# A change to a kernel

A Trainium2 kernel in Tile. Each change is traced through the code before it is run; then its result is given, and at the end why.

## The inputs

From the reference program:

~~~python
D_MODEL = 2048
BATCH = 1
SEQ = 512
DEPTH = 2
GRID_W = 64
CTX_LEN = 256
EPS = 1e-6
ROPE_BASE = 10000.0
CHUNK = 64
Q_BLOCK = 128
RET_HEADS = 4
RET_HD = 128
D_RET = RET_HEADS * RET_HD
GDN_HEADS = 4
GDN_HD = 128
D_GDN = GDN_HEADS * GDN_HD
GDN_CONV = 5
MLA_HEADS = 8
MLA_NOPE = 128
MLA_ROPE = 64
MLA_VD = 128
MLA_Q_RANK = 768
MLA_KV_RANK = 512
D_MLA = MLA_HEADS * MLA_VD
MLA_SCALE = (MLA_NOPE + MLA_ROPE) ** -0.5
D_MIX = D_RET + D_GDN + D_MLA
IN_SPLITS = (D_RET, D_RET, D_RET, D_RET,
             D_GDN, D_GDN, D_GDN, D_GDN, 2 * GDN_HEADS, 2 * GDN_HEADS,
             MLA_Q_RANK, MLA_KV_RANK, MLA_ROPE, D_MLA)
D_IN = sum(IN_SPLITS)
kernel_name = 'hybrid_ret_gdn_mla_prefix_dit'
_drawn_inputs = setup_inputs
def setup_inputs(seed: int = 0) -> dict:
    key = jax.random.key(seed)
    ks = jax.random.split(key, 20)
    f32 = jnp.float32
    def normal(k, shape, scale):
        return jax.random.normal(k, shape, f32) * scale
    def gain(k, shape):
        return 1.0 + 0.02 * jax.random.normal(k, shape, f32)
    base_decay = jnp.log(1.0 - 2.0 ** (-5.0 - jnp.arange(RET_HEADS, dtype=f32)))
    ret_log_decay = base_decay * jnp.exp(0.1 * jax.random.normal(ks[8], (DEPTH, 2, RET_HEADS), f32))
    dt = jnp.exp(jax.random.uniform(ks[10], (DEPTH, 2, GDN_HEADS), f32, math.log(1e-3), math.log(1e-1)))
    gdn_dt_bias = dt + jnp.log(-jnp.expm1(-dt))
    gdn_a_log = jnp.log(jax.random.uniform(ks[11], (DEPTH, 2, GDN_HEADS), f32, 1.0, 16.0))
    return {
        'x': normal(ks[0], (BATCH, SEQ, D_MODEL), 1.0),
        'c': normal(ks[1], (BATCH, D_MODEL), 1.0),
        'ctx': normal(ks[2], (BATCH, CTX_LEN, D_MODEL), 1.0),
        'c_ctx': normal(ks[3], (D_MODEL,), 1.0),
        'ada_w': normal(ks[4], (DEPTH, D_MODEL, 3 * D_MODEL), 0.5 * D_MODEL ** -0.5),
        'ada_b': normal(ks[5], (DEPTH, 3 * D_MODEL), 0.02),
        'norm_w': gain(ks[6], (DEPTH, D_MODEL)),
        'w_in': normal(ks[7], (DEPTH, D_MODEL, D_IN), D_MODEL ** -0.5),
        'ret_log_decay': ret_log_decay,
        'ret_norm_w': gain(ks[9], (DEPTH, RET_HD)),
        'gdn_conv_w': normal(ks[12], (DEPTH, GDN_CONV, 3 * D_GDN), GDN_CONV ** -0.5),
        'gdn_a_log': gdn_a_log,
        'gdn_dt_bias': gdn_dt_bias,
        'gdn_norm_w': gain(ks[13], (DEPTH, GDN_HD)),
        'mla_q_norm_w': gain(ks[14], (DEPTH, MLA_Q_RANK)),
        'mla_w_qb': normal(ks[15], (DEPTH, MLA_Q_RANK, MLA_HEADS * (MLA_NOPE + MLA_ROPE)), MLA_Q_RANK ** -0.5),
        'mla_kv_norm_w': gain(ks[16], (DEPTH, MLA_KV_RANK)),
        'mla_w_kvb': normal(ks[17], (DEPTH, MLA_KV_RANK, MLA_HEADS * (MLA_NOPE + MLA_VD)), MLA_KV_RANK ** -0.5),
        'w_out': normal(ks[18], (DEPTH, D_MIX, D_MODEL), D_MIX ** -0.5),
        'final_norm_w': gain(ks[19], (D_MODEL,)),
    }
def setup_inputs(seed=0):
    import zlib
    import numpy as np
    out = dict(_drawn_inputs(seed))
    spreads = {}
    factors = {'ada_b': 2.975,
     'norm_w': 8.0,
     'ret_norm_w': 8.0,
     'gdn_norm_w': 8.0,
     'mla_q_norm_w': 8.0,
     'mla_w_qb': 4.093,
     'mla_kv_norm_w': 8.0,
     'final_norm_w': 2.916}
    for name, (base, spread) in spreads.items():
        noise = np.random.default_rng([zlib.crc32(name.encode()), seed]).standard_normal(out[name].shape)
        drawn = base * np.exp(spread * noise) if base else spread * noise
        out[name] = __import__('jax').numpy.asarray(drawn.astype(out[name].dtype))
    for name, factor in factors.items():
        out[name] = (out[name] * factor).astype(out[name].dtype)
    return out
~~~

## The kernel

This version passes the check below. Parts that the changes do not touch are left out, as marked.

~~~python
import math
from contextlib import ExitStack
import numpy as np
import concourse.bass as bass
import concourse.tile as tile
from concourse import mybir
from concourse._compat import with_exitstack
F32 = mybir.dt.float32
F32R = mybir.dt.float32r
F16 = mybir.dt.float16
AF = mybir.ActivationFunctionType
ALU = mybir.AluOpType
# ... lines 13 to 15 left out
P = 128
DM = 2048
NL = 512
NX = 256
NT = NL + NX
DEPTH = 2
KD = DM // P
EPS = 1e-6
GRID_W = 64
ROPE_BASE = 10000.0
HD = 128
C_RET = 0
C_GDN = 2048
C_AB = 4096
C_CQ = 4112
C_CKV = 4880
C_KR = 5392
C_MG = 5456
NCH = 6
NLEV = 7
LOW = 20000
def _rope_tables(dim):
    rows = NL // GRID_W
    row = np.repeat(np.arange(rows), GRID_W).astype(np.float32)
    col = np.tile(np.arange(GRID_W), rows).astype(np.float32)
    q = dim // 4
# ... lines 42 to 78 stand in the diff
    blocks.append(sel)
    cst = np.concatenate(blocks, axis=1).astype(np.float32)
# ... lines 81 to 88 left out
    rope = np.concatenate([cos_r, sin_r], axis=1).astype(np.float32)
    ropem = np.concatenate([np.tile(cos_m, (2, 1)), np.tile(sin_m, (2, 1))], axis=1).astype(np.float32)
# ... lines 91 to 101 left out
):
    nc = tc.nc
    V, S, G, T = nc.vector, nc.scalar, nc.gpsimd, nc.tensor
    dma = nc.sync.dma_start
# ... lines 106 to 111 stand in the diff
        return ps.tile([P, 512], F32, name=name, tag="z", bufs=3)
    def pm(name="m"):
        return ps.tile([P, 1024], F32, name=name, tag="m", bufs=2)
    def pc(name="ch"):
# ... lines 116 to 130 stand in the diff
    V.memset(one1, 1.0)
    ident16 = const.tile([P, P], F16, name="ident16")
    V.tensor_copy(ident16, ident)
# ... lines 134 to 176 stand in the diff
        raw = wp.tile([P, 8, P], F32, name="raw", tag="raw", bufs=2)
        for ap, c0, ncol in segs:
            dma(out=raw[:, :n, c0:c0 + ncol],
                in_=ap[k0 * P:(k0 + n) * P].rearrange("(k p) c -> p k c", p=P))
        out_ = []
        for q0 in range(0, n, 4):
            q = min(4, n - q0)
            wh = wp.tile([P, 4, P], F32R, name="wh", tag="wh", bufs=3)
            wl = wp.tile([P, 4, P], F32R, name="wl", tag="wl", bufs=3)
            split(wh[:, :q, :m], wl[:, :q, :m], raw[:, q0:q0 + q, :m])
            out_ += [(wh[:, j, :m], wl[:, j, :m]) for j in range(q)]
        return out_
    def pmm(ws, xs, k0, nk, m, zl, zc):
        for j, (wh, wl) in enumerate(ws):
            k = k0 + j
            xh, xl = xs[k]
            for w, xx, first, last in ((wh, xh, True, False), (wh, xl, False, False), (wl, xh, False, True)):
                st, sp = first and k == 0, last and k == nk - 1
                T.matmul(zl[:m], lhsT=w, rhs=xx[:, NX:], start=st, stop=sp)
                if zc is not None:
                    T.matmul(zc[:m, :NX], lhsT=w, rhs=xx[:, :NX], start=st, stop=sp)
    def proj(segs, xs, m, need_ctx, ticks=False):
        nk = len(xs)
        zl = pz("zl")
        zc = pz("zc") if need_ctx else None
        for k0 in range(0, nk, 8):
            n = min(8, nk - k0)
            pmm(load_w(segs, k0, n, m), xs, k0, nk, m, zl, zc)
# ... lines 205 to 220 stand in the diff
            S.activation(out=dst[:m, 0:NX], in_=zc[:m, :NX], func=AF.Copy, scale=scale)
    def rsqrt(v, y, t):
        S.activation(out=y, in_=v, func=AF.Ln)
        S.activation(out=y, in_=y, func=AF.Exp, scale=-0.5)
        S.activation(out=t, in_=y, func=AF.Square)
        V.tensor_tensor(out=t, in0=t, in1=v, op=ALU.mult)
        V.tensor_scalar(out=t, in0=t, scalar1=-0.5, scalar2=1.5, op0=ALU.mult, op1=ALU.add)
        V.tensor_tensor(out=v, in0=y, in1=t, op=ALU.mult)
    def colsum(sq, lo):
        m = pm("ss")
        T.matmul(m[:, :NL], lhsT=ones, rhs=sq[:, NX:NT], start=True, stop=True)
# ... lines 232 to 238 stand in the diff
            V.tensor_scalar(out=v[:, :NX], in0=m[:, NL:NT], scalar1=inv, scalar2=EPS, op0=ALU.mult, op1=ALU.add)
        rsqrt(v[:, lo:NT], y[:, lo:NT], t[:, lo:NT])
        return v
    def sigmoid(e, src):
        S.activation(out=e, in_=src, func=AF.Abs)
        S.activation(out=e, in_=e, func=AF.Exp, scale=-1.0)
        S.activation(out=e, in_=e, func=AF.Ln, bias=one1[:e.shape[0]])
        V.scalar_tensor_tensor(out=e, in0=src, scalar=0.0, in1=e, op0=ALU.min, op1=ALU.subtract)
        S.activation(out=e, in_=e, func=AF.Exp)
    def silu_mul(dst, src, e):
        sigmoid(e, src)
        V.tensor_tensor(out=dst, in0=src, in1=e, op=ALU.mult)
    gate_d = [[dr.tile([P, NT], F32, name=f"gate_d{l}_{j}") for j in range(16)] for l in range(DEPTH)]
    mix_d = [[dr.tile([P, NT], F32, name=f"mix_d{l}_{j}") for j in range(16)] for l in range(DEPTH)]
    x_d = [[dr.tile([P, NT], F32, name=f"x_d{l}_{j}") for j in range(KD)] for l in range(DEPTH)]
    cq_d = [[dr.tile([P, NT], F32, name=f"cq_d{l}_{j}") for j in range(10)] for l in range(DEPTH)]
    rs_d = [[dr.tile([P, NT], F32, name=f"rs_d{l}_{j}") for j in range(2)] for l in range(DEPTH)]
    kr_d = [dr.tile([64, NT], F32, name=f"kr_d{l}") for l in range(DEPTH)]
    cs32 = const.tile([P, KD, 32], F32, name="cs32")
# ... lines 258 to 268 stand in the diff
            T.matmul(q[:, 2 * j:2 * j + 2], lhsT=e[:, j * P:(j + 1) * P], rhs=sel, start=True, stop=True)
        V.tensor_tensor(out=ada_t[l][:, n0:n0 + n, :],
                        in0=q[:, :2 * n].rearrange("p (a b) -> p a b", b=2),
                        in1=par[l, 0][:, n0:n0 + n].unsqueeze(2).to_broadcast([P, n, 2]), op=ALU.add)
        if 16 <= n0 < 32:
            k0 = n0 - 16
            V.tensor_scalar(out=s1[l][:, k0:k0 + n, :], in0=ada_t[l][:, n0:n0 + n, :],
                            scalar1=1.0, scalar2=None, op0=ALU.add)
            V.tensor_tensor(out=s1[l][:, k0:k0 + n, :], in0=s1[l][:, k0:k0 + n, :],
                            in1=par[l, 0][:, 48 + k0:48 + k0 + n].unsqueeze(2).to_broadcast([P, n, 2]), op=ALU.mult)
# ... lines 279 to 292 stand in the diff
        dma(out=raw, in_=ada_w[l, qd * 512:(qd + 1) * 512, s * 256:(s + 1) * 256].rearrange("(k p) c -> p k c", p=P))
        z = pz("ada")
        for g in range(4):
# ... lines 296 to 326 stand in the diff
        hh, hl = lslot(f"hh{k}"), lslot(f"hl{k}")
# ... lines 328 to 385 stand in the diff
                zl, zc = proj_in(l, (c0), hs, lo_ctx)
                z, e = ev("gz"), ev("ge")
# ... lines 388 to 391 left out
            accs = {}
            def latent(c0, j, need_ctx):
                kind = 0 if j < 6 else 1
                zl, zc = proj_in(l, (c0), hs, need_ctx)
                e = ev("ce")
# ... lines 397 to 415 stand in the diff
                dma(out=g[:, lo:NT], in_=gate_d[l][j][:, lo:])
                V.tensor_tensor(out=o[:, lo:], in0=o[:, lo:], in1=g[:, lo:NT], op=ALU.mult)
                dma(out=mix_d[l][j][:, lo:], in_=o[:, lo:])
            def kr_ab():
                zl, zc = proj_in(l, C_KR, hs, True)
# ... lines 421 to 466 left out
            def conv_in(dst, c0, grp, need_ctx):
# ... lines 468 to 482 left out
                e = mk("ce")
                silu_mul(dst[:, lo:NT], y[:, lo:NT], e[:, lo:NT])
# ... lines 485 to 491 stand in the diff
                g, be, gcol, egl, ekd, nbe = gs
                qT = pt("qT")
                qlo = NX if last else 0
# ... lines 495 to 513 left out
                for d in range(2):
# ... lines 515 to 534 left out
                    m = pm("qkp")
                    for n in qch:
# ... lines 537 to 543 stand in the diff
                        T.matmul(m[:, sl], lhsT=kT[:, sl], rhs=kT[:, sl], start=True, stop=True)
                    for n in range(NCH):
# ... lines 546 to 585 left out
                    for _ in range(2):
                        m = pm("rp")
# ... lines 588 to 594 stand in the diff
                            sl = slice(n * P, (n + 1) * P)
                            T.matmul(m[:, sl], lhsT=X[:, sl], rhs=R[:, sl], start=True, stop=True)
# ... lines 597 to 601 left out
                    for n in order:
                        sl = slice(n * P, (n + 1) * P)
                        p_ = pc("chain")
                        if St is None:
# ... lines 606 to 626 stand in the diff
                                V.scalar_tensor_tensor(out=S2, in0=St, scalar=egl[:, n, cl:cl + 1],
                                                       in1=p_[:, 2 * P:3 * P], op0=ALU.mult, op1=ALU.add)
# ... lines 629 to 639 left out
            def ret_head(h):
                qlo = NX if last else 0
                pq = []
                for which in range(2):
                    need = which == 1 or not last
                    lo = 0 if need else NX
# ... lines 646 to 657 stand in the diff
                    split(hi[:, lo:], lo_[:, lo:], z[:, lo:])
                    pq.append((hi, lo_))
                (qh, ql), (kh, kl) = pq
                zl, zc = proj_in(l, (C_RET + 1024 + h * P), hs, True)
# ... lines 662 to 664 left out
                for n in range(NCH):
                    T.transpose(m[:, n * P:(n + 1) * P], z[:, n * P:(n + 1) * P], ident)
                vh, vl = pt("vh", F32R), pt("vl", F32R)
# ... lines 668 to 674 stand in the diff
                    V.tensor_scalar(out=tb[:, o:o + 448], in0=dl[:, :448], scalar1=0.0, scalar2=la, op0=ALU.max, op1=ALU.mult)
# ... lines 676 to 718 left out
            fill = [lambda j=j: gate(C_RET + 1536 + j * P, j) for j in range(4)]
# ... lines 720 to 749 stand in the diff
            for j in range(10):
                kind = 0 if j < 6 else 1
# ... lines 752 to 756 left out
                hi, lo_ = lslot("ch"), lslot("cl")
                split(hi[:, lo:], lo_[:, lo:], t[:, lo:])
# ... lines 759 to 775 stand in the diff
            ropes = {}
            def up(h):
                if h % 2 == 0:
                    segs = [(wq[:, (h + e) * 192 + 128:(h + e) * 192 + 192], 64 * e, 64) for e in range(2)]
                    zl, zc = proj(segs, cq, P, not last)
# ... lines 781 to 788 stand in the diff
                for seg, xs, need in ((wq[:, h * 192:h * 192 + P], cq, not last), (wkv[:, h * 256:h * 256 + P], ckv, True),
                                      (wkv[:, h * 256 + P:h * 256 + 2 * P], ckv, True)):
                    zl, zc = proj([(seg, 0, P)], xs, P, need)
# ... lines 792 to 815 left out
            def softmax(src, dst):
                mx, sm_, rc = sm("mx", [P, 1]), sm("sm_", [P, 1]), sm("rc", [P, 1])
                V.tensor_reduce(out=mx, in_=src, op=ALU.max, axis=AX.X)
                V.tensor_scalar(out=mx, in0=mx, scalar1=-SC, scalar2=None, op0=ALU.mult)
                S.activation(out=dst, in_=src, func=AF.Exp, bias=mx, scale=SC, accum_out=sm_)
                V.reciprocal(rc, sm_)
# ... lines 822 to 835 stand in the diff
                for j in range(NCH):
                    so = 512 + j * P if j < 2 else (j - 2) * P
# ... lines 838 to 845 stand in the diff
                        T.matmul(acc, lhsT=a[:, sl], rhs=b, start=j == 0 and n == 0, stop=j == NCH - 1 and n == 2)
                V.tensor_tensor(out=res[:, NX:], in0=acc, in1=g[:, NX:], op=ALU.mult)
                if not last:
# ... lines 849 to 855 stand in the diff
                    for j in range(2):
# ... lines 857 to 864 stand in the diff
                        sl = slice(j * P, (j + 1) * P)
                        js = slice(256 * j, 256 * j + 256)
# ... lines 867 to 925 stand in the diff
_OUTS = [((1, 512, 2048), 'float32')]
def kernel(**inputs):
# ... lines 928 to 935 left out
    for name, a in feed.items():
        arrays[f"in_{name}_dram"] = a
        args.append(nc.dram_tensor(f"in_{name}_dram", a.shape, _mybir.dt.from_np(a.dtype), kind="ExternalInput").ap())
    for i, (shape, dtype) in enumerate(_OUTS):
        dt = _mybir.dt.from_np(np.dtype(dtype))
        args.append(nc.dram_tensor(f"out_{i}_dram", shape, dt, kind="ExternalOutput").ap())
# ... lines 942 to 946 left out
~~~

## The check

Each version is built for the chip and then run in the instruction-level simulator with its race detector on. The run must end, and the outputs must be finite and agree with the reference within bounds. A version can fail by a data race, a semaphore race, a deadlock, NaN or inf, wrong values, a read of memory that it has not written, or a refusal by the build. The simulator fills memory that was never written with NaN and refuses most reads of bytes that still belong to an earlier tile. Tile gives a tile its slot at its first write; tiles of one tag take their slots in the order in which the code first writes them, while other ready work may be reordered; a deadlock over slots is found when the kernel is built.

## Change 1, to the kernel above

~~~diff
--- before.py
+++ after.py
@@ -42,37 +42,27 @@
     inv = (np.float32(ROPE_BASE) ** (-np.arange(q, dtype=np.float32) / np.float32(q))).astype(np.float32)
     cos = np.zeros((dim, NL), np.float32)
     sin = np.zeros((dim, NL), np.float32)
-    perm = np.zeros((dim, dim), np.float32)
     for half, pos in enumerate((row, col)):
         ang = inv[:, None] * pos[None, :]
         for part in range(2):
             o = half * 2 * q + part * q
             cos[o:o + q] = np.cos(ang)
-            sin[o:o + q] = np.sin(ang)
-        o = half * 2 * q
-        for j in range(q):
-            perm[o + q + j, o + j] = -1.0
-            perm[o + j, o + q + j] = 1.0
-    return cos, sin, perm
+            sin[o:o + q] = np.sin(ang) * (1.0 if part else -1.0)
+    return cos, sin
 def _consts():
     i = np.arange(P)
     r, c = i[:, None], i[None, :]
     big = np.float32(1e30)
     blocks = [np.eye(P)]
-    cos_r, sin_r, perm_r = _rope_tables(HD)
-    cos_m, sin_m, perm_m = _rope_tables(64)
-    blocks.append(perm_r)
-    pm = np.zeros((P, P))
-    pm[:64, :64] = perm_m
-    pm[64:, 64:] = perm_m
-    blocks.append(pm)
+    cos_r, sin_r = _rope_tables(HD)
+    cos_m, sin_m = _rope_tables(64)
     blocks.append((r <= c) * 1.0)
     blocks.append((r >= c) * 1.0)
     blocks.append(np.where(c >= r, 0.0, -big))
     blocks.append(np.where(c <= r, 0.0, -big))
     blocks.append(np.where(c < r, 0.0, big))
     blocks.append(np.where(c > r, 0.0, big))
-    sel = np.zeros((P, P))
+    sel = np.zeros((P, 2))
     for g in range(4):
         for j in range(2):
             sel[32 * g + j, j] = 1.0
@@ -106,6 +96,7 @@
     const = ctx.enter_context(tc.tile_pool(name="const", bufs=1))
     lp = ctx.enter_context(tc.tile_pool(name="lp", bufs=32))
     wp = ctx.enter_context(tc.tile_pool(name="wp", bufs=2))
+    wk = ctx.enter_context(tc.tile_pool(name="wk", bufs=1))
     ps = ctx.enter_context(tc.tile_pool(name="ps", bufs=1, space=PSUM))
     dr = ctx.enter_context(tc.tile_pool(name="dr", bufs=1, space=DRAM))
     def pz(name="z"):
@@ -116,15 +107,28 @@
         return ps.tile([P, 512], F32, name=name, tag="ch", bufs=1)
     def lslot(name):
         return lp.tile([P, NT], F32R, name=name, tag="L")
+    BUFS = {"t": 4, "ev": 3, "p": 6, "d": 4, "xr": 1, "lacc": 1}
+    def w_(tag, name, dt=F32):
+        return wk.tile([P, NT], dt, name=name, tag=tag, bufs=BUFS[tag])
+    mk = lambda name: w_("t", name)
+    ev = lambda name: w_("ev", name)
+    def abuf(name, n):
+        return wk.tile([P, 1024], F32, name=name, tag="a", bufs=1)[:, :n]
+    def hbuf(name, n, dt):
+        t = wk.tile([P, 2048 // mybir.dt.size(dt)], dt, name=name, tag="h", bufs=5)
+        return t[:, :n]
+    XTAGS = ["ev"] * 3 + ["a", "xr", "lacc"] + ["d"] * 4 + ["p"] * 6
+    def xtile(k):
+        return abuf(f"xt{k}", NT) if XTAGS[k] == "a" else w_(XTAGS[k], f"xt{k}")
     S.preload_act_table_set("natural_log_exp_and_others")
-    cst = const.tile([P, 10 * P], F32, name="cst")
+    cst = const.tile([P, 7 * P + 2], F32, name="cst")
     dma(out=cst, in_=k_cst)
     blk = lambda j: cst[:, j * P:(j + 1) * P]
-    ident, rot_r, rot_m = blk(0), blk(1), blk(2)
-    gmask = (blk(3), blk(4))
-    neg_t = (blk(5), blk(6))
-    pos_s = (blk(7), blk(8))
-    sel = cst[:, 9 * P:9 * P + 2]
+    ident = blk(0)
+    gmask = (blk(1), blk(2))
+    neg_t = (blk(3), blk(4))
+    pos_s = (blk(5), blk(6))
+    sel = cst[:, 7 * P:7 * P + 2]
     ones = const.tile([P, P], F32, name="ones")
     V.memset(ones, 1.0)
     one1 = const.tile([P, 1], F32, name="one1")
@@ -134,43 +138,37 @@
     lev16 = const.tile([P, 2, NLEV, P], F16, name="lev16")
     def bc_rows(name, src, n):
         t = const.tile([P, n], F32, name=name)
-        dma(out=t, in_=src.partition_broadcast(P))
+        G.dma_start(out=t, in_=src.partition_broadcast(P))
         return t
     ld_b = bc_rows("ld_b", ret_log_decay.rearrange("l d h -> (l d h)"), 16)
     al_b = bc_rows("al_b", gdn_a_log.rearrange("l d h -> (l d h)"), 16)
     dt_b = bc_rows("dt_b", gdn_dt_bias.rearrange("l d h -> (l d h)"), 16)
     ngx = const.tile([P, 16], F32, name="ngx")
-    S.activation(out=ngx, in_=al_b, func=AF.Exp)
-    V.tensor_scalar(out=ngx, in0=ngx, scalar1=-1.0, scalar2=None, op0=ALU.mult)
     par = {}
-    def load_params(pool):
-        rows = lambda ap: ap.rearrange("(n p) -> n p", p=P)
-        for l in range(DEPTH):
-            for half in range(2):
-                st = pool.tile([P, P], F32, name="pst", tag="pst", bufs=1)
-                V.memset(st, 0.0)
-                if half == 0:
-                    dma(out=st[0:48], in_=rows(ada_b[l]))
-                    dma(out=st[48:64], in_=rows(norm_w[l]))
-                    dma(out=st[64:80], in_=rows(final_norm_w))
-                    dma(out=st[80:96], in_=rows(c[0]))
-                    dma(out=st[96:112], in_=rows(c_ctx))
-                else:
-                    for j in range(5):
-                        dma(out=st[12 * j:12 * j + 12], in_=rows(gdn_conv_w[l, j]))
-                    dma(out=st[60:66], in_=rows(mla_q_norm_w[l]))
-                    dma(out=st[66:70], in_=rows(mla_kv_norm_w[l]))
-                    dma(out=st[70:71], in_=rows(ret_norm_w[l]))
-                    dma(out=st[71:72], in_=rows(gdn_norm_w[l]))
-                p_ = pc("pst_ps")
-                T.transpose(p_[:, :P], st, ident)
-                d = const.tile([P, P], F32, name=f"par{l}{half}")
-                V.tensor_copy(d, p_[:, :P])
-                par[l, half] = d
+    rows = lambda ap: ap.rearrange("(n p) -> n p", p=P)
+    def col_params(parts, n, name):
+        st = mk("pst")
+        V.memset(st[:, :P], 0.0)
+        o = 0
+        for ap in parts:
+            r = ap.shape[0] // P
+            G.dma_start(out=st[o:o + r, :P], in_=rows(ap))
+            o += r
+        p_ = pz("pst_ps")
+        T.transpose(p_[:, :P], st[:, :P], ident)
+        d = const.tile([P, n], F32, name=name)
+        V.tensor_copy(d, p_[:, :n])
+        return d
+    def load_params(l):
+        par[l, 0] = col_params([ada_b[l], norm_w[l], final_norm_w], 80, f"par{l}0")
+        par[l, 1] = col_params([gdn_conv_w[l, j] for j in range(5)] +
+                               [mla_q_norm_w[l], mla_kv_norm_w[l], ret_norm_w[l], gdn_norm_w[l]], 72, f"par{l}1")
     def split(hi, lo, src):
         S.copy(hi, src)
         V.tensor_tensor(out=lo, in0=src, in1=hi.bitcast(F32), op=ALU.subtract)
-    def load_w(segs, k0, n, m):
+    def load_w(segs, k0, n, m, first=True):
+        if not first:
+            return load_w_(segs, k0, n, m)
         with tc.high_priority():
             return load_w_(segs, k0, n, m)
     def load_w_(segs, k0, n, m):
@@ -205,16 +203,29 @@
             if ticks:
                 tick()
         return zl, zc
-    first_segs = [[(w_in[0][:, C_KR:C_KR + 64], 0, 64), (w_in[0][:, C_AB:C_AB + 16], 64, 16)],
-                  [(w_in[0][:, C_GDN:C_GDN + P], 0, P)], [(w_in[0][:, C_GDN + 512:C_GDN + 512 + P], 0, P)]]
+    FIRST = (C_KR, C_GDN, C_GDN + 512)
     ready = {}
+    def in_segs(l, c0):
+        if c0 == C_KR:
+            return [(w_in[l][:, C_KR:C_KR + 64], 0, 64), (w_in[l][:, C_AB:C_AB + 16], 64, 16)], 80
+        return [(w_in[l][:, c0:c0 + P], 0, P)], P
+    def first_groups(l, produce):
+        hs = []
+        za, zb = pm("f1"), pm("f2")
+        zs = [(pz("zl"), pz("zc")), (za[:, :512], za[:, 512:] if l < DEPTH - 1 else None), (zb[:, :512], zb[:, 512:])]
+        for qd in range(4):
+            hs += produce(qd)
+            for c0, (zl, zc) in zip(FIRST, zs):
+                segs, m = in_segs(l, c0)
+                pmm(load_w(segs, 4 * qd, 4, m, False), hs, 4 * qd, KD, m, zl, zc)
+        for c0, z in zip(FIRST, zs):
+            ready[l, c0] = z
+        return hs
     def proj_in(l, c0, hs, need_ctx):
-        if l == 0 and c0 in ready:
-            return ready.pop(c0)
-        if c0 == C_KR:
-            segs = [(w_in[l][:, C_KR:C_KR + 64], 0, 64), (w_in[l][:, C_AB:C_AB + 16], 64, 16)]
-            return proj(segs, hs, 80, need_ctx, True)
-        return proj([(w_in[l][:, c0:c0 + P], 0, P)], hs, P, need_ctx, True)
+        if (l, c0) in ready:
+            return ready.pop((l, c0))
+        segs, m = in_segs(l, c0)
+        return proj(segs, hs, m, need_ctx, True)
     def evac(dst, zl, zc, m=P, scale=1.0):
         S.activation(out=dst[:m, NX:NT], in_=zl[:m], func=AF.Copy, scale=scale)
         if zc is not None:
@@ -232,7 +243,7 @@
         if lo == 0:
             T.matmul(m[:, NL:NT], lhsT=ones, rhs=sq[:, :NX], start=True, stop=True)
         return m
-    def rstd_from(m, mk, lo, inv):
+    def rstd_from(m, lo, inv):
         v, y, t = mk("rv"), mk("ry"), mk("rt")
         V.tensor_scalar(out=v[:, NX:NT], in0=m[:, :NL], scalar1=inv, scalar2=EPS, op0=ALU.mult, op1=ALU.add)
         if lo == 0:
@@ -258,11 +269,11 @@
     ada_t = [const.tile([P, 48, 2], F32, name=f"ada_t{l}") for l in range(DEPTH)]
     s1 = [const.tile([P, KD, 2], F32, name=f"s1_{l}") for l in range(DEPTH)]
     def prep_c():
-        sil = const.tile([P, 32], F32, name="sil")
-        silu_mul(sil, par[0, 0][:, 80:112], const.tile([P, 32], F32, name="sile"))
+        cc = col_params([c[0], c_ctx], 32, "cc")
+        silu_mul(cc, cc, mk("sile")[:, :32])
         V.memset(cs32, 0.0)
         for j in range(2):
-            V.tensor_copy(cs32[:, :, j], sil[:, 16 * j:16 * j + 16])
+            V.tensor_copy(cs32[:, :, j], cc[:, 16 * j:16 * j + 16])
     def ada_finish(l, n0, n, e, alloc):
         q = alloc("ada_q")
         for j in range(n):
@@ -279,14 +290,14 @@
     def ada_early(l, s):
         z = pc("ada")
         for k in range(KD):
-            raw = lp.tile([P, 512], F32, name="araw", tag="L")
+            raw = hbuf("araw", 512, F32)
             dma(out=raw, in_=ada_w[l, k * P:(k + 1) * P, s * 512:(s + 1) * 512])
             g = k % 4
             T.matmul(z[32 * g:32 * g + 32], lhsT=cs32[:, k, :], rhs=raw,
                      start=k < 4, stop=k >= 12, tile_position=(0, 32 * g))
-        e = lp.tile([P, 512], F32, name="ada_e", tag="L")
-        S.copy(e, z)
-        ada_finish(l, 4 * s, 4, e, pc)
+        e = mk("ada_e")
+        S.copy(e[:, :512], z)
+        ada_finish(l, 4 * s, 4, e, pz)
     ada_state = {}
     def ada_quad(l, s, qd):
         raw = wp.tile([P, 4, 256], F32, name="araw", tag="raw", bufs=2)
@@ -296,31 +307,31 @@
             T.matmul(z[32 * g:32 * g + 32, :256], lhsT=cs32[:, 4 * qd + g, :], rhs=raw[:, g, :],
                      start=True, stop=True, tile_position=(0, 32 * g))
         if qd == 0:
-            ada_state[0] = wp.tile([P, 256], F32, name="ada_e", tag="ada_e", bufs=1)
+            ada_state[0] = wp.tile([P, 256], F32, name="ada_e", tag="ada_e", bufs=2)
             S.copy(ada_state[0], z[:, :256])
         else:
             e = ada_state[0]
             V.tensor_tensor(out=e, in0=e, in1=z[:, :256], op=ALU.add)
         if qd == 3:
-            ada_finish(l, 2 * s, 2, ada_state[0], pz)
+            ada_state[1] = (l, 2 * s, 2, ada_state[0], pz)
     ada_jobs = iter([(0, s, q) for s in range(16, 24) for q in range(4)] +
                     [(1, s, q) for s in range(24) for q in range(4)])
     def tick():
+        if 1 in ada_state:
+            ada_finish(*ada_state.pop(1))
         j = next(ada_jobs, None)
         if j:
             ada_quad(*j)
-    def xtags(pool):
-        return lambda name: pool.tile([P, NT], F32, name=name, tag="xt", bufs=4)
-    def sq_acc(acc, first, src, lo, mk):
+    def sq_acc(acc, first, src, lo):
         if first:
             S.activation(out=acc[:, lo:NT], in_=src, func=AF.Square)
         else:
             t = mk("sq")
             S.activation(out=t[:, lo:NT], in_=src, func=AF.Square)
             V.tensor_tensor(out=acc[:, lo:NT], in0=acc[:, lo:NT], in1=t[:, lo:NT], op=ALU.add)
-    def make_h(l, k, xt, rstd, mk):
+    def make_h(l, k, xk, rstd):
         t = mk("hx")
-        V.tensor_tensor(out=t, in0=xt[:, k, :], in1=rstd, op=ALU.mult)
+        V.tensor_tensor(out=t, in0=xk, in1=rstd, op=ALU.mult)
         for a, b, j in ((NX, NT, 0), (0, NX, 1)):
             S.activation(out=t[:, a:b], in_=t[:, a:b], func=AF.Identity,
                          scale=s1[l][:, k, j:j + 1], bias=ada_t[l][:, k, j:j + 1])
@@ -328,58 +339,51 @@
         split(hh, hl, t)
         return hh, hl
     def start():
-        with tc.tile_pool(name="xp0", bufs=1) as xp:
-            mk = xtags(xp)
-            load_params(xp)
-            prep_c()
-            for o in range(0, 2 * NLEV * P, 768):
-                w = min(768, 2 * NLEV * P - o)
-                lv = mk("lv")
-                dma(out=lv[:, :w], in_=k_lev[:, o:o + w])
-                V.tensor_copy(lev16.rearrange("p a b c -> p (a b c)")[:, o:o + w], lv[:, :w])
-            xt = xp.tile([P, KD, NT], F32, name="xt_all")
-            acc = xp.tile([P, NT], F32, name="acc")
-            for qd in range(4):
-                for i in range(NCH):
-                    src = ctxt[0, i * P:(i + 1) * P] if i < 2 else x[0, (i - 2) * P:(i - 1) * P]
-                    n = mk("xn")
-                    dma(out=n[:, :512], in_=src[:, qd * 512:(qd + 1) * 512])
-                    m = pm("xtp")
-                    for j in range(4):
-                        T.transpose(m[:, j * P:(j + 1) * P], n[:, j * P:(j + 1) * P], ident)
-                    V.tensor_copy(xt[:, 4 * qd:4 * qd + 4, i * P:(i + 1) * P],
-                                  m[:, :512].rearrange("p (a b) -> p a b", b=P))
-            for k in range(KD):
-                sq_acc(acc, k == 0, xt[:, k, :], 0, mk)
-            rstd = rstd_from(colsum(acc, 0), mk, 0, 1.0 / DM)
-            hs = []
-            za, zb = pm("f1"), pm("f2")
-            zs = [(pz("zl"), pz("zc")), (za[:, :512], za[:, 512:]), (zb[:, :512], zb[:, 512:])]
-            for qd in range(4):
-                ada_early(0, qd)
-                ada_early(0, 4 + qd)
-                for k in range(4 * qd, 4 * qd + 4):
-                    hs.append(make_h(0, k, xt, rstd, mk))
-                for gi, (zl, zc) in enumerate(zs):
-                    m = 80 if gi == 0 else P
-                    pmm(load_w(first_segs[gi], 4 * qd, 4, m), hs, 4 * qd, KD, m, zl, zc)
-            for c0, z in zip((C_KR, C_GDN, C_GDN + 512), zs):
-                ready[c0] = z
-            for k in range(KD):
-                dma(out=x_d[0][k], in_=xt[:, k, :])
+        prep_c()
+        load_params(0)
+        xn = []
+        for qd in range(4):
+            for i in range(NCH):
+                src = ctxt[0, i * P:(i + 1) * P] if i < 2 else x[0, (i - 2) * P:(i - 1) * P]
+                n = lp.tile([P, 512], F32, name="xn", tag="L")
+                dma(out=n, in_=src[:, qd * 512:(qd + 1) * 512])
+                xn.append(n)
+        xt = []
+        acc = mk("acc")
+        for k in range(KD):
+            m = pm("xtp")
+            for i in range(NCH):
+                T.transpose(m[:, i * P:(i + 1) * P], xn[6 * (k // 4) + i][:, (k % 4) * P:(k % 4 + 1) * P], ident)
+            t = xtile(k)
+            V.tensor_copy(t, m[:, :NT])
+            xt.append(t)
+            sq_acc(acc, k == 0, t, 0)
+        rstd = rstd_from(colsum(acc, 0), 0, 1.0 / DM)
+        def produce(qd):
+            ada_early(0, qd)
+            ada_early(0, 4 + qd)
+            return [make_h(0, k, xt[k], rstd) for k in range(4 * qd, 4 * qd + 4)]
+        hs = first_groups(0, produce)
+        for k in range(KD):
+            dma(out=x_d[0][k], in_=xt[k])
+        for o in range(0, 2 * NLEV * P, 768):
+            w = min(768, 2 * NLEV * P - o)
+            lv = mk("lv")
+            dma(out=lv[:, :w], in_=k_lev[:, o:o + w])
+            V.tensor_copy(lev16.rearrange("p a b c -> p (a b c)")[:, o:o + w], lv[:, :w])
+        S.activation(out=ngx, in_=al_b, func=AF.Exp)
+        V.tensor_scalar(out=ngx, in0=ngx, scalar1=-1.0, scalar2=None, op0=ALU.mult)
+        load_params(1)
         return hs
     def phase_a(l, hs):
         last = l == DEPTH - 1
         parB = par[l, 1]
-        with tc.tile_pool(name=f"g{l}", bufs=1) as gp:
-            mk = lambda name: gp.tile([P, NT], F32, name=name, tag="t", bufs=4)
-            ev = lambda name: gp.tile([P, NT], F32, name=name, tag="ev", bufs=3)
-            pt = lambda name, dt=F32: gp.tile([P, NT], dt, name=name, tag="p", bufs=6)
-            dt_ = lambda name, dt=F32: gp.tile([P, NT], dt, name=name, tag="d", bufs=4)
-            at_ = lambda name: gp.tile([P, 896], F32, name=name, tag="a", bufs=1)
-            xr_ = lambda name, dt: gp.tile([P, NT], dt, name=name, tag="xr", bufs=1)
-            h16 = lambda name: gp.tile([P, NT], F16, name=name, tag="h", bufs=6)
-            sm = lambda name, shape: gp.tile(shape, F32, name=name)
+        if True:
+            pt = lambda name, dt=F32: w_("p", name, dt)
+            dt_ = lambda name, dt=F32: w_("d", name, dt)
+            xr_ = lambda name, dt: w_("xr", name, dt)
+            h16 = lambda name: hbuf(name, NT, F16)
+            sm = lambda name, shape: wk.tile(shape, F32, name=name, tag=name, bufs=1)
             c6 = lambda ap: ap[:, :NT].rearrange("p (n c) -> p n c", c=P)
             def gate(c0, j):
                 lo_ctx = not last
@@ -397,19 +401,19 @@
                 lo = 0 if need_ctx else NX
                 evac(e, zl, zc)
                 if kind not in accs:
-                    accs[kind] = gp.tile([P, NT], F32, name="lacc", tag="lacc", bufs=1)
-                    sq_acc(accs[kind], True, e[:, lo:], lo, mk)
+                    accs[kind] = w_("lacc", "lacc")
+                    sq_acc(accs[kind], True, e[:, lo:], lo)
                 else:
-                    sq_acc(accs[kind], False, e[:, lo:], lo, mk)
+                    sq_acc(accs[kind], False, e[:, lo:], lo)
                 dma(out=cq_d[l][j][:, lo:], in_=e[:, lo:])
                 if j == 5 or j == 9:
                     n = 768 if kind == 0 else 512
-                    r = rstd_from(colsum(accs[kind], lo), mk, lo, 1.0 / n)
+                    r = rstd_from(colsum(accs[kind], lo), lo, 1.0 / n)
                     dma(out=rs_d[l][kind][:, lo:], in_=r[:, lo:NT])
             def out_norm(o, lo, wcol, j):
                 sq = mk("osq")
                 S.activation(out=sq[:, lo:NT], in_=o[:, lo:], func=AF.Square)
-                r = rstd_from(colsum(sq, lo), mk, lo, 1.0 / HD)
+                r = rstd_from(colsum(sq, lo), lo, 1.0 / HD)
                 V.scalar_tensor_tensor(out=o[:, lo:], in0=o[:, lo:], scalar=wcol, in1=r[:, lo:NT],
                                        op0=ALU.mult, op1=ALU.mult)
                 g = mk("og")
@@ -485,7 +489,7 @@
             def l2(dst, lo, scale):
                 sq = mk("lsq")
                 S.activation(out=sq[:, lo:NT], in_=dst[:, lo:], func=AF.Square)
-                r = rstd_from(colsum(sq, lo), mk, lo, 1.0)
+                r = rstd_from(colsum(sq, lo), lo, 1.0)
                 V.scalar_tensor_tensor(out=dst[:, lo:], in0=dst[:, lo:], scalar=scale, in1=r[:, lo:NT],
                                        op0=ALU.mult, op1=ALU.mult)
             def gdn_head(h, gs):
@@ -537,7 +541,7 @@
                         sl = slice(n * P, (n + 1) * P)
                         T.matmul(m[:, sl], lhsT=kT[:, sl], rhs=qT[:, sl], start=True, stop=True)
                     V.tensor_tensor(out=att[:, qlo:], in0=m[:, qlo:NT], in1=et[:, qlo:NT], op=ALU.mult)
-                    A = at_("A")
+                    A = abuf("A", NT)
                     m = pm("kkp")
                     for n in range(NCH):
                         sl = slice(n * P, (n + 1) * P)
@@ -588,7 +592,7 @@
                         for n in range(NCH):
                             sl = slice(n * P, (n + 1) * P)
                             T.matmul(m[:, sl], lhsT=A[:, sl], rhs=Xt[:, sl], start=True, stop=True)
-                        R = gp.tile([P, NT], F32R, name="R", tag="t", bufs=4)
+                        R = w_("t", "R", F32R)
                         V.tensor_tensor(out=c6(R), in0=bc(ident), in1=c6(m), op=ALU.subtract)
                         m = pm("xrp")
                         for n in range(NCH):
@@ -606,21 +610,21 @@
                             r = vn[:, sl]
                         else:
                             T.matmul(p_[:, 0:P], lhsT=kT[:, sl], rhs=St, start=True, stop=True)
-                            r = gp.tile([P, P], F32, name="r", tag="sr", bufs=2)
+                            r = wk.tile([P, P], F32, name="r", tag="sr", bufs=1)
                             V.scalar_tensor_tensor(out=r, in0=p_[:, 0:P], scalar=nbe[:, n, cl:cl + 1],
                                                    in1=vn[:, sl], op0=ALU.mult, op1=ALU.add)
                         T.matmul(p_[:, P:2 * P], lhsT=Xt[:, sl], rhs=r, start=True, stop=True)
                         if n != order[-1]:
-                            vd = gp.tile([P, P], F32, name="vd", tag="svd", bufs=2)
+                            vd = wk.tile([P, P], F32, name="vd", tag="svd", bufs=1)
                             V.tensor_scalar(out=vd, in0=p_[:, P:2 * P], scalar1=ekd[:, n, cl:cl + 1], scalar2=None,
                                             op0=ALU.mult)
                             vnew = None
                         if n in qch:
-                            vnew = gp.tile([P, P], F32, name="vnew", tag="svn", bufs=2)
+                            vnew = wk.tile([P, P], F32, name="vnew", tag="svn", bufs=1)
                             S.copy(vnew, p_[:, P:2 * P])
                         if n != order[-1]:
                             T.matmul(p_[:, 2 * P:3 * P], lhsT=kn[:, sl], rhs=vd, start=True, stop=True)
-                            S2 = gp.tile([P, P], F32, name="St", tag="ss", bufs=2)
+                            S2 = wk.tile([P, P], F32, name="St", tag="ss", bufs=2)
                             if St is None:
                                 V.tensor_copy(S2, p_[:, 2 * P:3 * P])
                             else:
@@ -646,12 +650,12 @@
                     zl, zc = proj_in(l, (C_RET + 512 * which + h * P), hs, need)
                     z = ev("rz")
                     evac(z, zl, zc, scale=1.0 if which == 0 else HD ** -0.5)
-                    m = pm("rot")
-                    T.matmul(m[:, :NL], lhsT=rot_r, rhs=z[:, NX:], start=True, stop=True)
-                    t, ct = mk("rs"), mk("rc")
+                    r, t, ct = mk("rr"), mk("rs"), mk("rc")
+                    for b in range(4):
+                        dma(out=r[32 * b:32 * b + 32, :NL], in_=z[32 * (b ^ 1):32 * (b ^ 1) + 32, NX:])
                     dma(out=t[:, :NL], in_=k_rope[:, NL:])
                     dma(out=ct[:, :NL], in_=k_rope[:, :NL])
-                    V.tensor_tensor(out=t[:, :NL], in0=m[:, :NL], in1=t[:, :NL], op=ALU.mult)
+                    V.tensor_tensor(out=t[:, :NL], in0=r[:, :NL], in1=t[:, :NL], op=ALU.mult)
                     V.tensor_tensor(out=z[:, NX:], in0=z[:, NX:], in1=ct[:, :NL], op=ALU.mult)
                     V.tensor_tensor(out=z[:, NX:], in0=z[:, NX:], in1=t[:, :NL], op=ALU.add)
                     hi, lo_ = pt("rh", F32R), pt("rl", F32R)
@@ -668,7 +672,7 @@
                 split(vh, vl, m[:, :NT])
                 la = ld_b[:, 8 * l + h:8 * l + h + 1]
                 lb = ld_b[:, 8 * l + 4 + h:8 * l + 4 + h + 1]
-                tb, tb2 = at_("tb"), xr_("tb2", F32)
+                tb, tb2 = abuf("tb", 896), xr_("tb2", F32)
                 for o in (0, 448):
                     dl, t2 = mk("dl"), mk("t2")
                     dma(out=dl[:, :448], in_=k_delta[:, o:o + 448])
@@ -720,30 +724,25 @@
             fill += [lambda j=j: latent(C_CQ + j * P, j, not last) for j in range(6)]
             fill += [lambda j=j: latent(C_CKV + j * P, 6 + j, True) for j in range(4)]
             fill += [lambda j=j: gate(C_MG + j * P, 8 + j) for j in range(8)]
+            nf = [6, 6, 5, 5]
             for h in range(4):
                 gdn_head(h, gs)
-                for f in fill[4 * h:4 * h + 4]:
-                    f()
-            for f in fill[16:18]:
-                f()
-            for h in range(4):
+                for _ in range(nf[h]):
+                    fill.pop(0)()
                 ret_head(h)
-                for f in fill[18 + h:19 + h]:
-                    f()
     def phase_b(l):
         last = l == DEPTH - 1
         parB = par[l, 1]
         qlo = NX if last else 0
         SC = (128 + 64) ** -0.5
-        with tc.tile_pool(name=f"m{l}", bufs=1) as mp:
-            mk = lambda name: mp.tile([P, NT], F32, name=name, tag="t", bufs=4)
-            sm = lambda name, shape: mp.tile(shape, F32, name=name, tag=name, bufs=4)
-            rope = mp.tile([P, 2 * NL], F32, name="ropem")
+        if True:
+            sm = lambda name, shape: wk.tile(shape, F32, name=name, tag=name, bufs=4)
+            rope = abuf("ropem", 2 * NL)
             dma(out=rope, in_=k_ropem)
             rs = []
             for j in range(2):
                 lo = qlo if j == 0 else 0
-                t = mp.tile([P, NT], F32, name=f"rs{j}", tag="p_", bufs=8)
+                t = w_("p", f"rs{j}")
                 dma(out=t[:, lo:], in_=rs_d[l][j][:, lo:])
                 rs.append(t)
             cs = []
@@ -759,17 +758,17 @@
                 cs.append((hi, lo_))
             cq, ckv = cs[:6], cs[6:]
             def rope_apply(z):
-                m = pm("rotm")
-                T.matmul(m[:, :NL], lhsT=rot_m, rhs=z[:, NX:], start=True, stop=True)
-                t = mk("rt")
-                V.tensor_tensor(out=t[:, :NL], in0=m[:, :NL], in1=rope[:, NL:], op=ALU.mult)
+                r = mk("rt")
+                for b in range(8):
+                    dma(out=r[16 * b:16 * b + 16, :NL], in_=z[16 * (b ^ 1):16 * (b ^ 1) + 16, NX:])
+                V.tensor_tensor(out=r[:, :NL], in0=r[:, :NL], in1=rope[:, NL:], op=ALU.mult)
                 V.tensor_tensor(out=z[:, NX:], in0=z[:, NX:], in1=rope[:, :NL], op=ALU.mult)
-                V.tensor_tensor(out=z[:, NX:], in0=z[:, NX:], in1=t[:, :NL], op=ALU.add)
+                V.tensor_tensor(out=z[:, NX:], in0=z[:, NX:], in1=r[:, :NL], op=ALU.add)
             z = mk("krz")
             dma(out=z[0:64], in_=kr_d[l])
             dma(out=z[64:128], in_=kr_d[l])
             rope_apply(z)
-            krh, krl = mp.tile([P, NT], F32R, name="krh"), mp.tile([P, NT], F32R, name="krl")
+            krh, krl = w_("xr", "krh", F32R), w_("lacc", "krl", F32R)
             split(krh, krl, z)
             wq, wkv = mla_w_qb[l], mla_w_kvb[l]
             heads = {}
@@ -781,8 +780,8 @@
                     z = mk("qrz")
                     evac(z, zl, zc)
                     rope_apply(z)
-                    a = mp.tile([P, NT], F32R, name="qrh", tag="qrh", bufs=2)
-                    b = mp.tile([P, NT], F32R, name="qrl", tag="qrl", bufs=2)
+                    a = w_("d", "qrh", F32R)
+                    b = w_("d", "qrl", F32R)
                     split(a[:, qlo:], b[:, qlo:], z[:, qlo:])
                     ropes[h // 2] = (a, b)
                 r = []
@@ -822,14 +821,14 @@
                 V.tensor_scalar(out=dst, in0=dst, scalar1=rc, scalar2=None, op0=ALU.mult)
             def attend(h):
                 _, _, (vh, vl) = heads[h]
-                g = mk("g")
+                g = ev("g")
                 dma(out=g[:, qlo:], in_=gate_d[l][8 + h][:, qlo:])
-                res = mk("res")
+                res = ev("res")
                 pts = []
                 for i in range(4):
                     m = pm("sc")
                     scores(h, slice(NX + i * P, NX + (i + 1) * P), NT, m, 0)
-                    p_ = mp.tile([P, NT], F32, name="p_", tag="p_", bufs=8)
+                    p_ = w_("p", "p_")
                     softmax(m[:, :NT], p_)
                     pts.append(p_)
                 acc = pc("oacc")
@@ -838,8 +837,8 @@
                     z = pz("ptp")
                     for i in range(4):
                         T.transpose(z[:, i * P:(i + 1) * P], pts[i][:, so:so + P], ident)
-                    th = mp.tile([P, NL], F32R, name="th", tag="th", bufs=3)
-                    tl = mp.tile([P, NL], F32R, name="tl", tag="tl", bufs=3)
+                    th = hbuf("th", NL, F32R)
+                    tl = hbuf("tl", NL, F32R)
                     split(th, tl, z)
                     sl = slice(j * P, (j + 1) * P)
                     for n, (a, b) in enumerate(((vh, th), (vh, tl), (vl, th))):
@@ -849,7 +848,7 @@
                     m = pm("scc")
                     for i in range(2):
                         scores(h, slice(i * P, (i + 1) * P), 256, m, 512 * i)
-                    p_ = mp.tile([P, NT], F32, name="pc_", tag="p_", bufs=8)
+                    p_ = w_("p", "pc_")
                     for i in range(2):
                         softmax(m[:, 512 * i:512 * i + 256], p_[:, 256 * i:256 * i + 256])
                     z = pz("ptc")
@@ -857,8 +856,8 @@
                         for i in range(2):
                             T.transpose(z[:, 256 * j + i * P:256 * j + (i + 1) * P],
                                         p_[:, 256 * i + j * P:256 * i + (j + 1) * P], ident)
-                    th = mp.tile([P, NL], F32R, name="th", tag="th", bufs=3)
-                    tl = mp.tile([P, NL], F32R, name="tl", tag="tl", bufs=3)
+                    th = hbuf("th", NL, F32R)
+                    tl = hbuf("tl", NL, F32R)
                     split(th, tl, z)
                     acc = pc("oacc")
                     for j in range(2):
@@ -867,59 +866,77 @@
                         for n, (a, b) in enumerate(((vh, th), (vh, tl), (vl, th))):
                             T.matmul(acc[:, :NX], lhsT=a[:, sl], rhs=b[:, js], start=j == 0 and n == 0, stop=j == 1 and n == 2)
                     V.tensor_tensor(out=res[:, :NX], in0=acc[:, :NX], in1=g[:, :NX], op=ALU.mult)
-                dma(out=mix_d[l][8 + h][:, qlo:], in_=res[:, qlo:])
+                if h < 7:
+                    dma(out=mix_d[l][8 + h][:, qlo:], in_=res[:, qlo:])
+                return res
             up(0)
             for h in range(8):
-                attend(h)
+                res = attend(h)
                 if h < 7:
                     up(h + 1)
-    def phase_c(l):
+            return res
+    def phase_c(l, res):
         last = l == DEPTH - 1
         lo = NX if last else 0
-        with tc.tile_pool(name=f"x{l}", bufs=1) as xp:
-            mk = xtags(xp)
-            ms = []
-            for j in range(16):
+        ms = []
+        for j in range(16):
+            if j < 15:
                 t = mk("mx")
                 dma(out=t[:, lo:], in_=mix_d[l][j][:, lo:])
-                hi, lo_ = lslot("mh"), lslot("ml")
-                split(hi[:, lo:], lo_[:, lo:], t[:, lo:])
-                ms.append((hi, lo_))
-            xt = xp.tile([P, KD, NT], F32, name="xt_all")
-            acc = xp.tile([P, NT], F32, name="acc")
-            for k in range(KD):
-                xo = mk("xo")
-                dma(out=xo[:, lo:], in_=x_d[l][k][:, lo:])
-                zl, zc = proj([(w_out[l][:, k * P:(k + 1) * P], 0, P)], ms, P, not last)
-                V.scalar_tensor_tensor(out=xt[:, k, NX:], in0=zl, scalar=ada_t[l][:, 32 + k, 0:1], in1=xo[:, NX:],
-                                       op0=ALU.mult, op1=ALU.add)
-                if not last:
-                    V.scalar_tensor_tensor(out=xt[:, k, :NX], in0=zc[:, :NX], scalar=ada_t[l][:, 32 + k, 1:2],
-                                           in1=xo[:, :NX], op0=ALU.mult, op1=ALU.add)
-                    dma(out=x_d[l + 1][k], in_=xt[:, k, :])
-                sq_acc(acc, k == 0, xt[:, k, lo:], lo, mk)
-            rstd = rstd_from(colsum(acc, lo), mk, lo, 1.0 / DM)
+            else:
+                t = res
+            hi, lo_ = lslot("mh"), lslot("ml")
+            split(hi[:, lo:], lo_[:, lo:], t[:, lo:])
+            ms.append((hi, lo_))
+        acc = mk("acc")
+        xt = []
+        nat = {}
+        for k in range(KD):
+            xo = mk("xo")
+            dma(out=xo[:, lo:], in_=x_d[l][k][:, lo:])
+            zl, zc = proj([(w_out[l][:, k * P:(k + 1) * P], 0, P)], ms, P, not last, True)
+            xk = xo if last else xtile(k)
+            V.scalar_tensor_tensor(out=xk[:, NX:], in0=zl, scalar=ada_t[l][:, 32 + k, 0:1], in1=xo[:, NX:],
+                                   op0=ALU.mult, op1=ALU.add)
             if not last:
-                return [make_h(l + 1, k, xt, rstd, mk) for k in range(KD)]
-            for k in range(KD):
-                V.scalar_tensor_tensor(out=xt[:, k, NX:], in0=xt[:, k, NX:], scalar=par[0, 0][:, 64 + k:65 + k],
-                                       in1=rstd[:, NX:], op0=ALU.mult, op1=ALU.mult)
-            for i in range(4):
-                for qd in range(4):
-                    z = pz("fo")
-                    for j in range(4):
-                        T.transpose(z[:, j * P:(j + 1) * P], xt[:, 4 * qd + j, NX + i * P:NX + (i + 1) * P], ident)
-                    o = mk("fo")
-                    if qd % 2:
-                        S.copy(o[:, :512], z)
-                    else:
-                        V.tensor_copy(o[:, :512], z)
-                    dma(out=out[0, i * P:(i + 1) * P, qd * 512:(qd + 1) * 512], in_=o[:, :512])
+                V.scalar_tensor_tensor(out=xk[:, :NX], in0=zc[:, :NX], scalar=ada_t[l][:, 32 + k, 1:2],
+                                       in1=xo[:, :NX], op0=ALU.mult, op1=ALU.add)
+                dma(out=x_d[l + 1][k], in_=xk)
+                xt.append(xk)
+            sq_acc(acc, k == 0, xk[:, lo:], lo)
+            if last:
+                S.activation(out=xk[:, NX:], in_=xk[:, NX:], func=AF.Copy, scale=par[0, 0][:, 64 + k:65 + k])
+                z = pm("fo")
+                for i in range(4):
+                    T.transpose(z[:, i * P:(i + 1) * P], xk[:, NX + i * P:NX + (i + 1) * P], ident)
+                for i in range(4):
+                    if k % 6 == 0:
+                        nat[i, k // 6] = w_(("p", "p", "d")[k // 6] if i < 3 or k // 6 == 2 else ("ev", "ev")[k // 6],
+                                            f"nat{i}_{k // 6}")
+                    o = nat[i, k // 6][:, (k % 6) * P:(k % 6 + 1) * P]
+                    (V.tensor_copy if i % 2 else S.copy)(o, z[:, i * P:(i + 1) * P])
+        if not last:
+            rstd = rstd_from(colsum(acc, lo), lo, 1.0 / DM)
+            return first_groups(l + 1, lambda qd: [make_h(l + 1, k, xt[k], rstd) for k in range(4 * qd, 4 * qd + 4)])
+        m = pm("fs")
+        for i in range(4):
+            T.matmul(m[:, i:i + 1], lhsT=acc[:, NX + i * P:NX + (i + 1) * P], rhs=ones[:, 0:1], start=True, stop=True)
+        v, y, t = (wk.tile([P, 4], F32, name=n, tag=n, bufs=1) for n in ("fv", "fy", "ft"))
+        V.tensor_scalar(out=v, in0=m[:, :4], scalar1=1.0 / DM, scalar2=EPS, op0=ALU.mult, op1=ALU.add)
+        rsqrt(v, y, t)
+        for i in range(4):
+            for g in range(3):
+                n = min(6, KD - 6 * g) * P
+                o = nat[i, g][:, :n]
+                if (3 * i + g) % 2:
+                    S.activation(out=o, in_=o, func=AF.Copy, scale=v[:, i:i + 1])
+                else:
+                    V.tensor_scalar(out=o, in0=o, scalar1=v[:, i:i + 1], scalar2=None, op0=ALU.mult)
+                dma(out=out[0, i * P:(i + 1) * P, g * 768:g * 768 + n], in_=o)
     hs = start()
     for l in range(DEPTH):
         phase_a(l, hs)
-        phase_b(l)
-        hs = phase_c(l)
+        hs = phase_c(l, phase_b(l))
 _INS = ['x', 'c', 'ctx', 'c_ctx', 'ada_w', 'ada_b', 'norm_w', 'w_in', 'ret_log_decay', 'ret_norm_w',
         'gdn_conv_w', 'gdn_a_log', 'gdn_dt_bias', 'gdn_norm_w', 'mla_q_norm_w', 'mla_w_qb',
         'mla_kv_norm_w', 'mla_w_kvb', 'w_out', 'final_norm_w']
~~~

### Trace

1. The diff in order.
   - `_rope_tables` drops `perm` and puts a sign into `sin`. `_consts` drops two blocks, and `sel` becomes `(P, 2)`.
   - One pool `wk` replaces the per-phase pools, with tags t 4, ev 3, p 6, d 4, xr 1, lacc 1, a 1, h 5. `cst` becomes `7 * P + 2` wide.
   - `bc_rows` loads move to `G.dma_start`, and `ngx` moves. `col_params` builds `par` and `cc`.
   - `first_groups` and `ready[l, c0]` now serve both layers. `ada_finish` waits for the next tick.
   - `start` is rewritten with `xn` in tag L and `xt` spread over `XTAGS`.
   - r, vd and vnew go from two buffers to one; h16 goes from six to five.
   - Rope rotation uses DMA instead of a matmul.
   - `ret_head` is interleaved with `gdn_head`.
   - `res` of head 7 stays in SBUF. `phase_c` ticks, and the last layer transposes per k into `nat`.

2. Constants. Blocks are now the identity, two masks, two `neg_t`, two `pos_s` and `sel`: 7·128+2 = 898 columns. `gmask` is 1,2, `neg_t` 3,4 and `pos_s` 5,6, which is the append order. `sel` at 7·P spans two columns. All indices match.

3. Does the DMA rotation equal the old matmul? Old: `perm[o+q+j, o+j] = -1` gives out[o+j] = -z[o+q+j], and the other half gives +z[o+j]. New: block b receives block b^1, and part 0 carries `-sin`. For 128 rows q = 32, so four blocks; for two stacked 64s q = 16, so eight blocks of 16. b = 0 reads 32:64 and b = 3 reads 64:96. The same values result. `r` is filled on all 128 partitions over `:NL` before it is multiplied, and `z[:, NX:]` is changed only after those reads, an order that Tile tracks.

4. `col_params`. `c[0]` and `c_ctx` give 16+16 = 32 rows. `par[l,0]` is 48+16+16 = 80, so norm is at 48 and final at 64, as `ada_finish` and `phase_c` index them. `par[l,1]` is 60+6+4+1+1 = 72, at the same offsets as before. The memset covers `[:, :P]`, so the transpose reads no unwritten bytes. `silu_mul(cc, cc, ...)` reads src before its final in-place write. Readers of columns 80:112 were only in `prep_c`, now `cc`.

5. `start` slots. 24 `xn` tiles of 2048 bytes fit the 32 L slots. `hh`/`hl` come later and need 32; the `xn` are dead once the transposes end, and these precede `make_h` through the sum. `XTAGS` has 3+1+1+1+4+6 = 16 entries, each within its tag's count. In tag t, `acc` and `sq`, then `rv`, `ry`, `rt`, then `hx` and `ada_e` never need more than four held. `pm("xtp")` holds six blocks in two banks. No cycle.

6. PSUM in `first_groups`. `m` is two double banks, `z` three, `ch` one: eight. za and zb take both m slots, zl/zc two z; `ada_early` uses `ch` and the third z; `load_params(1)` uses the third z too. Halves at 512 columns are bank-aligned, so each accumulation group owns its bank, which meets what the Trainium skill's PSUM page on accumulation asks of groups open at once that each use a start flag: not to share a bank and quadrant. In layer 1, za has no context half, matching `need_ctx` false for q, while the k group keeps both. Nothing lies between `phase_c(0)` and `phase_a(1)` that needs m. Consumption inside `phase_a` is partly left out, but it is the order layer 0 already follows with both m slots held.

7. Are the ada values ready? There are 32+96 = 128 jobs. The fill list has 4+6+4+8 = 22 projections; `nf` sums to 22. Layer 0 printed and implied projections in `phase_a`: 22 fills, 12 in ret, and the GDN ones, whose number is partly left out; 14 would make 48, or 96 ticks. `phase_c` adds 16·2 = 32, making 128. `make_h(1, ...)` needs scales and shifts s = 0..15 of layer 1, job 96; its finish falls on tick 97, in the first `phase_c` projection, before `first_groups`. The gate of s = 23 finishes at layer 1's first tick, before `phase_c(1)`. The deferred `ada_e` has two buffers and is popped before the next quad. The third z is taken by `ada_q`, released, then by `ada`.

8. Interleaving. Does `ret_head(0)` read a gate not yet written? The first six pops contain all four ret gates, so `gate_d[l][0..3]` is written first. `lacc` for kind 1 is first written at j = 6, after kind 0's last read at j = 5. All latents are popped before `phase_b`. Ret holds rh/rl twice plus vh/vl: six p. rr, rs, rc hold three t.

9. One-buffer r, vd, vnew. In a trip, r feeds the first matmul, vd the one with `kn` and vnew a left-out output product; each is consumed within its trip, so the next trip only waits. That stays open.

10. `phase_b`. g and res take ev, two of three. rs (2), then p_ (4) and pc_ (1), stay within six p after the rs die. qrh/qrl pairs use four d. krh in xr, krl in lacc, rope (1024 columns) in a of 1024. th/tl need two of five h, 512·4 = 2048 bytes each.

11. `phase_c`. Head 7 skips its mix DMA, and j = 15 uses `res`, so `mix_d[l][15]` has no reader. In the last layer, nat takes six p, two ev and four d, exactly within counts even with `res` in the third ev. xo in place: `sq_acc` reads before the channel gain is applied, so the mean square is of the ungained value. `fs` columns put token sums on token partitions, and v[:, i] matches nat[i, ·]. Groups are 6, 6, 4 blocks: 768, 768, 512 = 2048. ACT and DVE read one bank of `fo` alternately; Tile serializes same-bank access by two engines.

12. Space. Old gp: 12288+9216+18432+12288+3584+3072+9216+3072+4096 = 75264. New wk shared: 12288+9216+18432+12288+3072+3072+4096+10240+2560 = 75264, the same. Const and wp: cst −1528, par −832, sil −128, ada_e +1024, net −1464. New softmax and fv/fy/ft small tiles add some 500 bytes beside `phase_a`'s. The total falls below the passing one.

13. Operands. `S.activation` with `AF.Copy` and a `[P,1]` scale: the Trainium skill's ScalarE page takes scale as a per-partition pointer. The change gives GpSimd only DMAs into SBUF, touching no PSUM.

14. Weighing. Every printed path closes. The riskiest new access is the held za/zb over the layer border, whose consumption follows the order of layer 0; the open remainder is the five h slots. The forecast is a pass, with a slot deadlock as the main alternative.

Verdict before the run: it passes the check (chance of passing: 77 in 100).

### Result

The version passed the check.

## Why change 1 passed

A near version produced NaN or inf:

~~~text
NonfiniteError: gate_d0_12_101 has 98304 nan elements, 100%
~~~

From that version to this one:

~~~diff
--- before.py
+++ after.py
@@ -725,5 +725,5 @@
             fill += [lambda j=j: latent(C_CKV + j * P, 6 + j, True) for j in range(4)]
             fill += [lambda j=j: gate(C_MG + j * P, 8 + j) for j in range(8)]
-            nf = [5, 5, 4, 4]
+            nf = [6, 6, 5, 5]
             for h in range(4):
                 gdn_head(h, gs)
@@ -895,5 +895,5 @@
             xo = mk("xo")
             dma(out=xo[:, lo:], in_=x_d[l][k][:, lo:])
-            zl, zc = proj([(w_out[l][:, k * P:(k + 1) * P], 0, P)], ms, P, not last)
+            zl, zc = proj([(w_out[l][:, k * P:(k + 1) * P], 0, P)], ms, P, not last, True)
             xk = xo if last else xtile(k)
             V.scalar_tensor_tensor(out=xk[:, NX:], in0=zl, scalar=ada_t[l][:, 32 + k, 0:1], in1=xo[:, NX:],
~~~

The fragile place is the work list in `phase_a`. `fill` holds 4 + 6 + 4 + 8 = 22 closures, and they now run only through `fill.pop(0)()`, `nf[h]` times per head. `nf = [6, 6, 5, 5]` sums to 22, so the list empties exactly.

The near version had `[5, 5, 4, 4]`, which is 18. The last four entries, `gate(C_MG + j * P, 8 + j)` for j = 4 to 7, never ran, so `gate_d[0][12]` to `gate_d[0][15]` were never written. In `phase_b`, `attend(4)` loads `gate_d[l][8 + h]`, index 12. The message names `gate_d0_12` with 98304 NaN elements at 100%, and 128 · 768 = 98304: the whole layer-0 tile, as the count predicts. The other line that differs turns on ticks in `phase_c`; ticks write only the ada values, so it cannot fill `gate_d[0][12]`, and the message does not concern it.

The deciding rule comes from the code (a closure not popped writes nothing) and from the check's statement that memory never written holds NaN. Tile orders accesses that exist; it cannot supply a producer that was never issued.

The order inside the list also holds. The first six pops contain the four retention gates that `out_norm` reads, and the latents come in rising j, so `rs_d` and `cq_d` are complete before `phase_b`. The simulator's pass settles nothing about the chip.

The trace in hindsight. The forecast was right. Step 7 decided it: 22 fills, and `nf` summing to 22, which is exactly what the near version broke. It used the sum for the tick count and did not follow it to the reads of `gate_d[l][8 + h]`, but the count closes both. One detail is false: step 9 says that `r` feeds the first matmul, but in a trip where `r` is a tile the first matmul is `kT` by `St` and `r` feeds the next one; it is still consumed within the trip, so the conclusion stands.

Its 14 remaining GDN-side projections rest on left-out lines; given 14, 48 projections at two ticks make 96, and `phase_c` adds 32, giving 128 jobs. Step 9's use of `vnew` and step 14's five `h` slots, and the use of both `m` slots in step 6, also rest partly on left-out lines. The pass settles that no slot deadlock arises there.

To carry over. When a list of deferred producers changes from fixed slices to counted pops, add up the counts against the list's length and name the reader of each entry that would be left over.
